# Expert hidden activation and its transposes split into two 256-column halves across the vector, scalar and tensor engines

A Trainium2 kernel in raw Bass, reviewed for correctness before it was run.

## The reference

~~~python
import math
import jax, jax.numpy as jnp
from jax import lax
import numpy as np
D_MODEL = 1024
BATCH = 1
SEQ = 256
DEPTH = 1
N_MEM = 256
N_HEADS_A = 8
HEAD_DIM_A = 64
WIDTH_A = N_HEADS_A * HEAD_DIM_A
DILATED_PATTERNS = ((128, 1), (512, 4), (2048, 16))
N_HEADS_B = 8
QK_NOPE_DIM = 64
QK_ROPE_DIM = 32
V_DIM_B = 64
WIDTH_B = N_HEADS_B * V_DIM_B
Q_LORA_RANK = 256
KV_LORA_RANK = 128
ROPE_THETA = 10000.0
MIX_WIDTH = WIDTH_A + WIDTH_B
IN_PROJ_WIDTH = 3 * WIDTH_A + Q_LORA_RANK + KV_LORA_RANK + QK_ROPE_DIM
NUM_BUCKETS = 32
MAX_DISTANCE = 1024
N_HEADS_MEM = 4
HEAD_DIM_MEM = D_MODEL // N_HEADS_MEM
N_EXPERTS = 32
TOP_K = 4
D_EXPERT = D_MODEL
SWIGLU_LIMIT = 7.0
SWIGLU_ALPHA = 1.702
EXPERT_BLOCK = 256
Q_BLOCK = 128
EPS = 1e-6
NEG_INF = -1e30
kernel_name = "hybrid_dilated_mla_moe_encoder"
def rmsnorm(x, g):
    xf = x.astype(jnp.float32)
    y = xf * lax.rsqrt(jnp.mean(xf * xf, axis=-1, keepdims=True) + EPS)
    return (y * g.astype(jnp.float32)).astype(x.dtype)
def rope_cos_sin(positions):
    inv_freq = ROPE_THETA ** (-jnp.arange(0, QK_ROPE_DIM, 2, dtype=jnp.float32) / QK_ROPE_DIM)
    ang = positions.astype(jnp.float32)[..., None] * inv_freq
    return jnp.cos(ang), jnp.sin(ang)
def apply_rope(x, cos, sin):
    x1, x2 = jnp.split(x.astype(jnp.float32), 2, axis=-1)
    return jnp.concatenate([x1 * cos - x2 * sin, x1 * sin + x2 * cos], axis=-1).astype(x.dtype)
def rel_bucket(rel):
    nb = NUM_BUCKETS // 2
    max_exact = nb // 2
    ret = (rel > 0).astype(jnp.int32) * nb
    n = jnp.abs(rel)
    nf = jnp.maximum(n, max_exact).astype(jnp.float32)
    large = max_exact + (jnp.log(nf / max_exact) / math.log(MAX_DISTANCE / max_exact)
                         * (nb - max_exact)).astype(jnp.int32)
    large = jnp.minimum(large, nb - 1)
    return ret + jnp.where(n < max_exact, n, large)
def dilated_attention(q, k, v, positions, rel_bias):
    b, s = q.shape[:2]
    n_blocks = s // Q_BLOCK
    scale = HEAD_DIM_A ** -0.5
    def block(i):
        q0 = i * Q_BLOCK
        qb = lax.dynamic_slice_in_dim(q, q0, Q_BLOCK, axis=1)
        qpos = lax.dynamic_slice_in_dim(positions, q0, Q_BLOCK, axis=1)
        qidx = q0 + jnp.arange(Q_BLOCK)
        outs, lses = [], []
        for window, dil in DILATED_PATTERNS:
            half = window // (2 * dil)
            offs = jnp.arange(-half, half + 1) * dil
            kidx = qidx[:, None] + offs[None, :]
            valid = (kidx >= 0) & (kidx < s)
            kidx = jnp.clip(kidx, 0, s - 1)
            kg = k[:, kidx]
            vg = v[:, kidx]
            rel = positions[:, kidx] - qpos[:, :, None]
            bias = rel_bias[rel_bucket(rel)]
            sc = (jnp.einsum('bqhd,bqkhd->bqkh', qb, kg).astype(jnp.float32) * scale
                  + bias.astype(jnp.float32))
            sc = jnp.where(valid[None, :, :, None], sc, NEG_INF)
            lse = jax.nn.logsumexp(sc, axis=2)
            p = jnp.exp(sc - lse[:, :, None, :])
            outs.append(jnp.einsum('bqkh,bqkhd->bqhd', p, vg.astype(jnp.float32)))
            lses.append(lse)
        wts = jax.nn.softmax(jnp.stack(lses, axis=0), axis=0)
        o = jnp.sum(wts[..., None] * jnp.stack(outs, axis=0), axis=0)
        return o.astype(q.dtype)
    o = lax.map(block, jnp.arange(n_blocks))
    return o.transpose(1, 0, 2, 3, 4).reshape(b, s, WIDTH_A)
def mla_attention(q_nope, q_pe, k_nope, k_pe, v):
    b, s = q_nope.shape[:2]
    nb = s // Q_BLOCK
    scale = (QK_NOPE_DIM + QK_ROPE_DIM) ** -0.5
    def to_blocks(t):
        return t.reshape(b, nb, Q_BLOCK, *t.shape[2:]).swapaxes(0, 1)
    def block(args):
        qn, qp = args
        sc = (jnp.einsum('bqhd,bkhd->bhqk', qn, k_nope)
              + jnp.einsum('bqhr,bkr->bhqk', qp, k_pe)).astype(jnp.float32) * scale
        p = jax.nn.softmax(sc, axis=-1)
        return jnp.einsum('bhqk,bkhd->bqhd', p.astype(v.dtype), v)
    o = lax.map(block, (to_blocks(q_nope), to_blocks(q_pe)))
    return o.swapaxes(0, 1).reshape(b, s, WIDTH_B)
def hybrid_mixer(xn, positions, cos, sin, w_in, g_q_a, w_q_b, g_kv_a, w_kv_b,
                 rel_bias, g_out_a, g_out_b, w_o):
    b, s, _ = xn.shape
    z = xn @ w_in
    cuts = [WIDTH_A, 2 * WIDTH_A, 3 * WIDTH_A, 3 * WIDTH_A + Q_LORA_RANK,
            3 * WIDTH_A + Q_LORA_RANK + KV_LORA_RANK]
    qa, ka, va, zq, zkv, zkpe = jnp.split(z, cuts, axis=-1)
    shp_a = (b, s, N_HEADS_A, HEAD_DIM_A)
    o_a = dilated_attention(qa.reshape(shp_a), ka.reshape(shp_a), va.reshape(shp_a),
                            positions, rel_bias)
    q = (rmsnorm(zq, g_q_a) @ w_q_b).reshape(b, s, N_HEADS_B, QK_NOPE_DIM + QK_ROPE_DIM)
    q_nope, q_pe = jnp.split(q, [QK_NOPE_DIM], axis=-1)
    q_pe = apply_rope(q_pe, cos[:, :, None, :], sin[:, :, None, :])
    kv = (rmsnorm(zkv, g_kv_a) @ w_kv_b).reshape(b, s, N_HEADS_B, QK_NOPE_DIM + V_DIM_B)
    k_nope, v_b = jnp.split(kv, [QK_NOPE_DIM], axis=-1)
    k_pe = apply_rope(zkpe, cos, sin)
    o_b = mla_attention(q_nope, q_pe, k_nope, k_pe, v_b)
    o = jnp.concatenate([rmsnorm(o_a, g_out_a), rmsnorm(o_b, g_out_b)], axis=-1)
    return o @ w_o
def memory_cross_attention(hn, mem, g_mem, w_mq, w_mkv, w_mo):
    b, s, _ = hn.shape
    m = mem.shape[1]
    q = (hn @ w_mq).reshape(b, s, N_HEADS_MEM, HEAD_DIM_MEM)
    kv = (rmsnorm(mem, g_mem) @ w_mkv).reshape(b, m, 2, N_HEADS_MEM, HEAD_DIM_MEM)
    k, v = kv[:, :, 0], kv[:, :, 1]
    sc = jnp.einsum('bqhd,bmhd->bhqm', q, k).astype(jnp.float32) * HEAD_DIM_MEM ** -0.5
    p = jax.nn.softmax(sc, axis=-1)
    o = jnp.einsum('bhqm,bmhd->bqhd', p.astype(v.dtype), v).reshape(b, s, D_MODEL)
    return o @ w_mo
def moe_ffn(hn, w_router, b_router, w_gate_up, b_gate_up, w_down, b_down):
    b, s, d = hn.shape
    t = b * s
    xt = hn.reshape(t, d)
    logits = (xt @ w_router + b_router).astype(jnp.float32)
    top_val, top_idx = lax.top_k(logits, TOP_K)
    gates = jax.nn.softmax(top_val, axis=-1)
    n_assign = t * TOP_K
    flat_e = top_idx.reshape(-1)
    order = jnp.argsort(flat_e)
    sorted_e = flat_e[order]
    sorted_tok = (order // TOP_K).astype(jnp.int32)
    counts = jnp.bincount(flat_e, length=N_EXPERTS)
    padded = ((counts + EXPERT_BLOCK - 1) // EXPERT_BLOCK) * EXPERT_BLOCK
    ends = jnp.cumsum(padded)
    pad_start = ends - padded
    start = jnp.cumsum(counts) - counts
    dest = pad_start[sorted_e] + (jnp.arange(n_assign) - start[sorted_e])
    n_blk = -(-n_assign // EXPERT_BLOCK) + N_EXPERTS
    m_pad = n_blk * EXPERT_BLOCK
    tok_buf = jnp.zeros((m_pad,), jnp.int32).at[dest].set(sorted_tok)
    gate_buf = jnp.zeros((m_pad,), xt.dtype).at[dest].set(
        gates.reshape(-1)[order].astype(xt.dtype))
    block_expert = jnp.clip(
        jnp.searchsorted(ends, jnp.arange(n_blk) * EXPERT_BLOCK, side='right'),
        0, N_EXPERTS - 1)
    def expert_block(args):
        e, tok = args
        xb = xt[tok]
        gu = xb @ w_gate_up[e] + b_gate_up[e]
        gate, up = jnp.split(gu, 2, axis=-1)
        gate = jnp.minimum(gate, SWIGLU_LIMIT)
        up = jnp.clip(up, -SWIGLU_LIMIT, SWIGLU_LIMIT)
        hmid = (up + 1.0) * (gate * jax.nn.sigmoid(SWIGLU_ALPHA * gate))
        return hmid @ w_down[e] + b_down[e]
    out = lax.map(expert_block, (block_expert, tok_buf.reshape(n_blk, EXPERT_BLOCK)))
    out = out.reshape(m_pad, d) * gate_buf[:, None]
    y = jnp.zeros((t, d), xt.dtype).at[tok_buf].add(out)
    return y.reshape(b, s, d)
def setup_inputs(seed: int = 0) -> dict:
    key = jax.random.key(seed)
    ks = jax.random.split(key, 32)
    f32 = jnp.float32
    L = DEPTH
    def nrm(k, shape, scale):
        return jax.random.normal(k, shape, f32) * scale
    def gain(k, shape):
        return 1.0 + 0.05 * jax.random.normal(k, shape, f32)
    x = nrm(ks[0], (BATCH, SEQ, D_MODEL), 1.0)
    mem = nrm(ks[1], (BATCH, N_MEM, D_MODEL), 1.0)
    positions = (jnp.arange(SEQ, dtype=jnp.int32)[None, :]
                 + jax.random.randint(ks[2], (BATCH, 1), 0, 1024, dtype=jnp.int32))
    return {
        "x": x,
        "mem": mem,
        "positions": positions,
        "g_mix": gain(ks[3], (L, D_MODEL)),
        "w_in": nrm(ks[4], (L, D_MODEL, IN_PROJ_WIDTH), D_MODEL ** -0.5),
        "g_q_a": gain(ks[5], (L, Q_LORA_RANK)),
        "w_q_b": nrm(ks[6], (L, Q_LORA_RANK, N_HEADS_B * (QK_NOPE_DIM + QK_ROPE_DIM)), Q_LORA_RANK ** -0.5),
        "g_kv_a": gain(ks[7], (L, KV_LORA_RANK)),
        "w_kv_b": nrm(ks[8], (L, KV_LORA_RANK, N_HEADS_B * (QK_NOPE_DIM + V_DIM_B)), KV_LORA_RANK ** -0.5),
        "rel_bias": nrm(ks[9], (NUM_BUCKETS, N_HEADS_A), 0.5),
        "g_out_a": gain(ks[10], (L, WIDTH_A)),
        "g_out_b": gain(ks[11], (L, WIDTH_B)),
        "w_o": nrm(ks[12], (L, MIX_WIDTH, D_MODEL), MIX_WIDTH ** -0.5),
        "g_xattn": gain(ks[13], (L, D_MODEL)),
        "g_mem": gain(ks[14], (L, D_MODEL)),
        "w_mq": nrm(ks[15], (L, D_MODEL, D_MODEL), D_MODEL ** -0.5),
        "w_mkv": nrm(ks[16], (L, D_MODEL, 2 * D_MODEL), D_MODEL ** -0.5),
        "w_mo": nrm(ks[17], (L, D_MODEL, D_MODEL), D_MODEL ** -0.5),
        "g_moe": gain(ks[18], (L, D_MODEL)),
        "w_router": nrm(ks[19], (L, D_MODEL, N_EXPERTS), D_MODEL ** -0.5),
        "b_router": nrm(ks[20], (L, N_EXPERTS), 0.01),
        "w_gate_up": nrm(ks[21], (L, N_EXPERTS, D_MODEL, 2 * D_EXPERT), D_MODEL ** -0.5),
        "b_gate_up": nrm(ks[22], (L, N_EXPERTS, 2 * D_EXPERT), 0.02),
        "w_down": nrm(ks[23], (L, N_EXPERTS, D_EXPERT, D_MODEL), D_EXPERT ** -0.5),
        "b_down": nrm(ks[24], (L, N_EXPERTS, D_MODEL), 0.02),
        "g_final": gain(ks[25], (D_MODEL,)),
    }
def reference(x, mem, positions, g_mix, w_in, g_q_a, w_q_b, g_kv_a, w_kv_b, rel_bias,
              g_out_a, g_out_b, w_o, g_xattn, g_mem, w_mq, w_mkv, w_mo, g_moe,
              w_router, b_router, w_gate_up, b_gate_up, w_down, b_down, g_final):
    cos, sin = rope_cos_sin(positions)
    h = x
    for l in range(DEPTH):
        h = h + hybrid_mixer(rmsnorm(h, g_mix[l]), positions, cos, sin, w_in[l], g_q_a[l],
                             w_q_b[l], g_kv_a[l], w_kv_b[l], rel_bias, g_out_a[l],
                             g_out_b[l], w_o[l])
        h = h + memory_cross_attention(rmsnorm(h, g_xattn[l]), mem, g_mem[l], w_mq[l],
                                       w_mkv[l], w_mo[l])
        h = h + moe_ffn(rmsnorm(h, g_moe[l]), w_router[l], b_router[l], w_gate_up[l],
                        b_gate_up[l], w_down[l], b_down[l])
    return rmsnorm(h, g_final)
_drawn_inputs = setup_inputs
def setup_inputs(seed=0):
    import zlib
    import numpy as np
    out = dict(_drawn_inputs(seed))
    spreads = {}
    factors = {'g_xattn': 3.959, 'g_mem': 2.746, 'b_gate_up': 6.829, 'b_down': 7.861, 'b_router': 3.597}
    for name, (base, spread) in spreads.items():
        noise = np.random.default_rng([zlib.crc32(name.encode()), seed]).standard_normal(out[name].shape)
        drawn = base * np.exp(spread * noise) if base else spread * noise
        out[name] = __import__('jax').numpy.asarray(drawn.astype(out[name].dtype))
    for name, factor in factors.items():
        out[name] = (out[name] * factor).astype(out[name].dtype)
    return out
~~~

## The kernel before

This version passed the check below.

Parts that the change does not touch are left out, as marked.

~~~python
import concourse.bass as bass
from concourse import mybir
from contextlib import ExitStack
import numpy as np
P = 128
D = 1024
SEQ = 256
TT = SEQ // P
KC = D // P
HEADS, DH = 8, 64
WA = HEADS * DH
QL, KVL = 256, 128
ROPE, NOPE = 32, 64
DQB = NOPE + ROPE
ZW = 3 * WA + QL + KVL + ROPE
ZN = ZW // 4
MH, MDH = 4, 256
NB = 32
NE, TOPK = 32, 4
BLK = 64
NOVF = SEQ * TOPK // BLK
NARROW, SMALL = NE - 1, 32
NITEM = NE + NOVF + 4
ROWS = 2
SLOT = ROWS * 2048
NGU, NDN = KC // ROWS, KC // (2 * ROWS)
NCH = NGU + NDN
NSLOT = 12
LEAD = 2
PAIRED = range(7, 27)
QUARTERED = (NSLOT, NSLOT + NGU)
HALVED = (9, 11, NSLOT + 1, NSLOT + NGU + 1)
LAST_UP, LAST_DOWN = (NE - 1) * NCH + NGU - 1, NE * NCH - 1
EPS = 1e-6
NORMS = ("x", "mem", "z", "o", "h", "h2", "f")
MEANS = {"x": 1, "mem": 2, "z": 3, "o": 4, "h": 5, "h2": 6, "f": 8}
SCALES = {"x": 1, "z": 2, "h": 3, "h2": 4, "f": 6}
BIG = 4096.0
LIMIT, ALPHA = 7.0, 1.702
PATTERNS = ((128, 1), (512, 4), (2048, 16))
LARGE = (8, 15, 27, 50, 91, 166, 305, 559)
FROM = list(range(8)) + list(LARGE)
ORDER = list(range(15, 0, -1)) + [0] + list(range(17, 32))
STEPS = [-1e9] + [1 - FROM[b + 1] for b in range(14, 0, -1)] + [0] + [FROM[b - 16] for b in range(17, 32)]
C_ID = 0
C_UP = C_ID + P
C_IOTA = C_UP + P
C_EXP = C_IOTA + SEQ
C_STEP = C_EXP + NE
C_FREQ = C_STEP + 1
C_MOD = C_FREQ + ROPE // 2
C_ITEM = C_MOD + NE
C_END = C_ITEM + NITEM
G_MIX, G_X, G_MEM, G_MOE, G_OUT, G_QA, G_KVA = 0, 8, 16, 24, 32, 40, 42
G_END = 43
FRONT = 64
EXTRA = 512
# ... lines 58 to 73 left out
def encoder_kernel(nc, x, xT, mem, memT, pos, pos_col, posk, consts, log_counts, w_in, w_q_b, w_kv_b, rel_cur, rel_prev, w_o,
# ... lines 75 to 78 left out
    ALU = mybir.AluOpType
    ACT = mybir.ActivationFunctionType
    X = mybir.AxisListType.X
    ctx = ExitStack()
    with ctx:
        def sb(name, cols, dt=f32):
            return ctx.enter_context(nc.sbuf_tensor(name, [P, cols], dt))
# ... lines 86 to 180 left out
        NL = 4
        NPAIR, NSET = HEADS, 3
# ... lines 183 to 192 left out
        quad = ctx.enter_context(nc.psum_tensor("quad", [P, 2048], f32))
        bank = [quad[:, 512 * i:512 * (i + 1)] for i in range(4)]
        y_banks = ctx.enter_context(nc.psum_tensor("y_banks", [P, 2048], f32))
# ... lines 196 to 213 left out
        S = {n: ctx.enter_context(nc.semaphore(n)) for n in names}
        ld_eighth = [ctx.enter_context(nc.semaphore(f"ld_eighth{k}")) for k in range(KC)]
        ld_mkv = [ctx.enter_context(nc.semaphore(f"ld_mkv{k}")) for k in range(KC)]
        ld_tail = {LAST_DOWN: ld_eighth[4:8]}
        ld_slot = [ctx.enter_context(nc.semaphore(f"ld_slot{i}")) for i in range(NSLOT)]
# ... lines 219 to 245 left out
        NU = 2 * HEADS * TT
# ... lines 247 to 255 left out
        PIECES = ((0, 0, 512), (1, 0, 512), (0, 512, 512), (1, 512, 256), (1, 768, 256))
        PIECE_BANKS = (0, 1, 6, 7, 6)
        piece_sum = [stats_of["h2"][i // 4 * 3][:, i % 4 + i // 4 * 3:i % 4 + i // 4 * 3 + 1] for i in range(5)]
        COLUMN_BANKS = (2, 4, 3, 5, 4)
        WO_BANKS = (0, 1, 2, 3, 6, 4, 5, 7)
        WO_ORDER = (0, 1, 4, 2, 3, 5, 6, 7)
        PV_BANKS = (6,) * (NPAIR - 1) + (7,)
# ... lines 263 to 394 left out
        def _(act):
# ... lines 396 to 421 left out
            def mem_columns(k):
# ... lines 423 to 426 left out
                act.activation(nT[:, k, :], memT_flat[:, k * SEQ:(k + 1) * SEQ], ACT.Copy,
                               scale=gain[:, G_MEM + k:G_MEM + k + 1]).then_inc(S["mT_ready"], 1)
            act.wait_ge(S["ld_memT"], 16)
            for k in range(KC - 2):
                mem_columns(k)
            act.wait_ge(S["rs_ready"], SCALES["x"])
            for i in range(0, 8, 2):
                act.wait_ge(S["z_mm"], i + 1)
                act.activation(z[:, i // 4, (i % 4) * ZN:(i % 4 + 1) * ZN], bank[i][:, 0:ZN], ACT.Copy,
                               scale=stats_of["x"][3][:, i // 4:i // 4 + 1]).then_inc(S["z_act"], 1)
                if i == 0:
                    mem_columns(KC - 2)
# ... lines 439 to 450 left out
            def mem_values_out(j, b):
                act.wait_ge(S["v_mm"], j + 1)
                t, n = divmod(j, 2)
                act.activation(v_mem[:, t, n * 512:(n + 1) * 512], bank[b][:, :], ACT.Copy,
                               scale=stats_of["mem"][3][:, t:t + 1]).then_inc(S["v_ready"], 1)
            mem_keys(0, 4)
            mem_keys(1, 5)
            act.wait_ge(S["rs_ready"], SCALES["z"])
            for j in range(4):
                act.wait_ge(S["qb_mm"], j + 1)
                t, n = divmod(j, 2)
                act.activation(qb[:, t, n * 384:(n + 1) * 384], bank[j][:, 0:384], ACT.Copy,
                               scale=stats_of["z"][3][:, t:t + 1]).then_inc(S["qb_ready"], 1)
            for j in range(2):
                act.wait_ge(S["aT_mm"], j + 1)
                act.activation(qT_a[:, 2 * j:2 * j + 2, :], spl(bank[j][:, :], 2), ACT.Copy,
                               scale=-DH ** -0.5).then_inc(S["qTa_ready"], 1)
            mem_keys(2, 4)
            mem_keys(3, 5)
# ... lines 470 to 472 left out
            for j in range(4):
                act.wait_ge(S["q96_mm"], j + 1)
                act.activation(qT96[0:DQB, 2 * j:2 * j + 2, :], spl(bank[j][0:DQB, :], 2), ACT.Copy,
                               scale=DQB ** -0.5).then_inc(S["q96_ready"], 1)
            for j in range(4):
                act.wait_ge(S["k96_mm"], j + 1)
                act.activation(kT96[0:DQB, 2 * j:2 * j + 2, :], spl(bank[4 + j][0:DQB, :], 2), ACT.Copy).then_inc(S["k96_ready"], 1)
            def exponentials(c):
# ... lines 481 to 483 left out
                for g in range(2):
                    for t in range(TT):
                        u = 4 * c + 2 * g + t
                        src = score[c % NSET][:, g, t, :] if c < 4 else score_banks[:, c % 2, g, t, :]
                        ins = act.activation(score[c % NSET][:, g, t, :], src, ACT.Exp, bias=nmax[:, u:u + 1],
                                             scale=-1.0 if c < 4 else 1.0, accum_out=den[:, u:u + 1])
                ins.then_inc(S["e_ready"], 1)
            def transposed(c):
# ... lines 492 to 495 left out
            def pair_out(c):
                act.wait_ge(S["pv_mm"], c + 1)
                o = bank[PV_BANKS[c]][:, 0:SEQ]
                act.activation(oT[:, c, :], o, ACT.Copy, scale=gain[:, G_OUT + c:G_OUT + c + 1]).then_inc(S["oT_ready"], 1)
                dst = square_s[:, c % 2, :] if c % 4 else square_sum[:, c // 4, :]
                if c >= 2 and (c - 2) % 4:
                    act.wait_ge(S["oss_pool"], sums_through(c - 2))
                act.activation(dst, o, ACT.Square).then_inc(S["osq_ready"], 1)
# ... lines 504 to 520 left out
            for j in range(4):
                act.wait_ge(S["qm_mm"], j + 1)
                act.activation(qT_m[:, 2 * j:2 * j + 2, :], spl(bank[4 + j][:, :], 2), ACT.Copy,
                               scale=MDH ** -0.5).then_inc(S["qm_ready"], 1)
            def mem_transposed(v):
                act.wait_ge(S["pmT_mm"], v + 1)
# ... lines 527 to 533 left out
            for u in range(MH * TT):
# ... lines 535 to 537 left out
                act.activation(prob_m[:, u % NL, :], bank[(0, 1, 6, 7)[u % 4]][:, 0:SEQ], ACT.Exp, bias=nm8[:, u:u + 1],
                               scale=stats_of["h"][3][:, u % TT:u % TT + 1],
                               accum_out=dn8[:, u:u + 1]).then_inc(S["em_ready"], 1)
                if u % TT == 1 and u >= 3:
                    mem_transposed(u // TT - 1)
                if u == 7:
# ... lines 544 to 548 left out
            def piece_squared(j):
                t, lo, n = PIECES[j]
                act.wait_ge(S["h2_ready"], j + 1)
                act.activation(bank[PIECE_BANKS[j]][:, 0:n], h[:, t, lo:lo + n], ACT.Square, scale=D ** -0.5,
                               accum_out=piece_sum[j]).then_inc(S["h2_sq"], 1)
            def token_root(t):
                act.wait_ge(S["ms_ready"], MEANS["h2"] + t)
                act.activation(stats_of["h2"][2][:, t:t + 1], stats_of["h2"][1][:, t:t + 1], ACT.Sqrt).then_inc(S["root_ready"], 1)
            for j in range(3):
                piece_squared(j)
            token_root(0)
            for j in range(3, 5):
                piece_squared(j)
            token_root(1)
            def gathered_copy(w):
                act.wait_ge(S["gathered"], w + 2)
                act.activation(xg_s, bank[2][:, :], ACT.Copy).then_inc(S["xg_copied"], 1)
            for t in range(TT):
                act.wait_ge(S["gate_in"], t + 1)
                act.activation(eg[:, t, :], top[:, t, 0:TOPK], ACT.Exp, bias=nmax0[:, t:t + 1],
                               accum_out=esum[:, t:t + 1])
                act.activation(ex[:, t, :], lg[:, t, :], ACT.Exp, bias=nmax0[:, t:t + 1]).then_inc(S["gate_e"], 1)
            for i in range(2):
                act.wait_ge(S["gathered"], i + 1)
                act.activation(xg_s[:, 256 * i:256 * (i + 1)], bank[2 + i][:, 0:256], ACT.Copy).then_inc(S["xg_copied"], 1)
            act.wait_ge(S["gtT_mm"], 1)
            act.activation(gT, bank[4][0:NE, 0:SEQ], ACT.Copy).then_inc(S["gtT_ready"], 1)
            act.wait_ge(S["gtT_ready"], 1)
            act.wait_ge(S["xg_ready"], 2)
            act.wait_ge(S["gsel_ready"], 1)
            for t in range(TT):
                for n in range(2):
                    ins = act.activation(bank[4 + 2 * t + n][:, :], h[:, t, n * 512:(n + 1) * 512], ACT.Copy)
            ins.then_inc(S["out_copied"], 1)
            act.wait_ge(S["counts_ready"], 2)
            items = act.value_load(items_i[0:1, :], min_val=NE, max_val=NITEM - 1)
            act.wait_ge(S["ends_ready"], 1)
            wide = act.value_load(end_i[0:1, NARROW - 1:NARROW], min_val=NARROW, max_val=NITEM - 1)
            def sigmoids(w):
                act.wait_ge(S["gate_ready"], w + 1)
                act.activation(sig_s, gate_s, ACT.Sigmoid, scale=ALPHA).then_inc(S["sig_ready"], 1)
            def rest_of_item(w):
                act.wait_ge(S["hid_mm"], w + 1)
                for i in range(2):
                    act.activation(hT[:, 256 * i:256 * (i + 1)], bank[2][:, 256 * i:256 * (i + 1)], ACT.Copy).then_inc(S["hid_ready"], 1)
                act.wait_ge(S["gsel_mm"], w + 1)
                act.wait_ge(S["scattered"], w + 1)
                act.activation(gsel, bank[2][:, 0:TT * P], ACT.Copy).then_inc(S["gsel_ready"], 1)
                act.wait_ge(S["chunks_used"], w * NCH + NCH)
                for i in range(2):
                    act.activation(o_s[:, 256 * i:256 * (i + 1)], bank[3][:, 256 * i:256 * (i + 1)],
                                   ACT.Copy).then_inc(S["out_copied"], 1)
            with act.Fori(0, wide) as w:
                sigmoids(w)
                gathered_copy(w + 1)
                rest_of_item(w)
            with act.Fori(wide, items) as w:
                gathered_copy(w + 1)
                sigmoids(w)
                rest_of_item(w)
            fetch_table(4, ACT.Sqrt)
            ss, ms, y0, rs = stats_of["f"]
            act.wait_ge(S["y_done"], 1)
            act.activation(spare[:, 0:512], bank[4][:, :], ACT.Square, scale=D ** -0.5,
                           accum_out=ss[:, 0:1]).then_inc(S["f_sq"], 1)
            act.wait_ge(S["y_done"], 2)
            act.activation(col_area(0, D), y_banks[:, D:2 * D], ACT.Square, scale=D ** -0.5,
                           accum_out=ss[:, 2:3]).then_inc(S["f_sq"], 1)
            root("f", 2)
            for n, gained in ((0, "f_scaled"), (1, "fin_pool")):
                act.wait_ge(S[gained], 2 - n)
                if n == 0:
                    act.wait_ge(S["rs_ready"], SCALES["f"])
                act.activation(h[:, 0, n * 512:(n + 1) * 512], h[:, 0, n * 512:(n + 1) * 512], ACT.Copy,
                               scale=rs[:, 0:1]).then_inc(S["fin_act"], 1)
        @block.gpsimd
        def _(pool):
            pool.wait_ge(S["mem_row_out"], 1)
# ... lines 627 to 651 left out
        def _(dve):
# ... lines 653 to 677 left out
            for k in range(KC):
                if k == 1:
                    dve.wait_ge(S["ld_xT_lo"], 16)
                if k == KC // 2:
                    dve.wait_ge(S["ld_xT_hi"], 16)
                dve.tensor_scalar(nT[:, k, :], nT[:, k, :], gain[:, G_MIX + k:G_MIX + k + 1], None, ALU.mult).then_inc(S["xT_ready"], 1)
            dve.wait_ge(S["x_sq"], 2)
            mean_square("x", 2, D)
# ... lines 686 to 699 left out
            for t in range(TT):
                link(dve.tensor_scalar(ang[:, t * half:(t + 1) * half], cst[:, C_FREQ:C_FREQ + half],
                                       poscol[:, t:t + 1], None, ALU.mult))
            magic = 12582912.0
            link(dve.tensor_scalar(cnt_t, ang, float(1 / (2 * np.pi)), magic, ALU.mult, ALU.add))
# ... lines 705 to 731 left out
            for i in range(1, 8, 2):
                dve.wait_ge(S["z_mm"], i + 1)
                dve.tensor_scalar(z[:, i // 4, (i % 4) * ZN:(i % 4 + 1) * ZN], bank[i][:, 0:ZN],
                                  stats_of["x"][3][:, i // 4:i // 4 + 1], None, ALU.mult).then_inc(S["z_vec"], 1)
            dve.wait_ge(S["zT_mm"], 1)
            with_gain(znT[:, 0:2, :], spl(bank[6][:, :], 2), G_QA, 2, SEQ).then_inc(S["zT_ready"], 1)
# ... lines 738 to 773 left out
            for j in range(4):
# ... lines 775 to 780 left out
                dve.tensor_scalar(kd[:, 4 * n:4 * n + 4, 0:NOPE], src[:, :, 0:NOPE], r, None, ALU.mult)
                dve.tensor_scalar(vd[:, 4 * n:4 * n + 4, :], src[:, :, NOPE:NOPE + DH], r, None, ALU.mult).then_inc(S["kvb_ready"], 1)
            for j in range(2):
                dve.wait_ge(S["aT_mm"], 3 + j)
# ... lines 785 to 811 left out
            def score_maxima(c):
                dve.wait_ge(S["s_mm"], c + 1)
                dve.tensor_reduce(nmax[:, 4 * c:4 * c + 4], score_banks[:, c % 2, :, :, :].rearrange("p g t k -> p (g t) k"),
                                  X, ALU.max, negate=True).then_inc(S["s_read"], 1)
            def normalise(c):
                dve.wait_ge(S["e_ready"], c + 1)
# ... lines 818 to 911 left out
            def top_experts(t):
                dve.wait_ge(S["rt_mm"], t + 1)
                link(dve.scalar_tensor_tensor(lg[:, t, :], bank[t][:, 0:NE], stats_of["h2"][3][:, t:t + 1], brow, ALU.mult,
                                              ALU.add))
                link(dve.max(top[:, t, :], lg[:, t, :]))
                link(dve.max_index(topi[:, t, :], top[:, t, :], lg[:, t, :]))
                link(dve.tensor_tensor(oh[t], over(cst[:, C_EXP:C_EXP + NE].unsqueeze(1), [P, TOPK, NE]),
                                       over(topi[:, t, 0:TOPK].unsqueeze(2), [P, TOPK, NE]), ALU.is_equal))
                dve.tensor_reduce(mask_bf[:, t, :], oh[t].rearrange("p j e -> p e j"), X, ALU.max).then_inc(S["mask_ready"], 1)
                dve.wait_ge(S["mask_ready"], t + 1)
                dve.tensor_scalar(nmax0[:, t:t + 1], top[:, t, 0:1], -1.0, None, ALU.mult).then_inc(S["gate_in"], 1)
                link(dve.tensor_scalar(unset[:, t, :], mask_bf[:, t, :], BIG, -BIG, ALU.mult, ALU.add))
            def places(t):
                dve.wait_ge(S["rank_mm"], t + 1)
                link(dve.tensor_tensor(place_e[:, t, :], bank[(7, 4)[t]][:, 0:NE], unset[:, t, :], ALU.add))
            def choose(e, off, tiles=range(TT)):
                for t in tiles:
                    dve.tensor_scalar(pick[:, t, :], cst[:, bass.ds(off + C_IOTA, BLK)], place_e[:, t, bass.ds(e, 1)],
                                      stats_of["h2"][3][:, t:t + 1], ALU.is_equal, ALU.mult).then_inc(S["pick_ready"], 1)
            def choose_bias(e):
                dve.tensor_copy(bsel[0:96, :], over(cst[0:96, bass.ds(e + C_MOD, 1)], [96, BLK])).then_inc(S["bsel_ready"], 1)
            def columns_out(src, c, n):
                halves = gain[:, G_MOE:G_MOE + KC].rearrange("p (n c) -> p c n", n=2)[:, c:c + n, :]
                cols = [a[:, c * P:(c + n) * P].rearrange("p (c n s) -> p c n s", c=n, n=2) for a in (xgT, src)]
                dve.tensor_tensor(cols[0], cols[1], over(halves.unsqueeze(3), [P, n, 2, BLK]), ALU.mult).then_inc(S["xg_ready"], 1)
            def gathered_out(w):
                dve.wait_ge(S["xgT_mm"], w + 2)
# ... lines 939 to 959 left out
            cnt = bank[4][:, NE:2 * NE]
            link(dve.tensor_scalar(extra, cnt, float(BLK), None, ALU.is_gt))
            for m in range(2, SEQ // BLK):
                link(dve.scalar_tensor_tensor(extra, cnt, float(m * BLK), extra, ALU.is_gt, ALU.add))
            dve.tensor_copy(last_cnt, cnt[:, NARROW:NE])
            dve.tensor_copy(last0_i, extra[:, 0:1])
            dve.tensor_scalar(first_i, extra[:, 0:1], 1.0, None, ALU.add).then_inc(S["counts_ready"], 1)
            dve.wait_ge(S["gate_e"], 2)
            link(dve.reciprocal(ersum, esum))
# ... lines 969 to 975 left out
            own = extra[:, NARROW:NE]
            link(dve.tensor_scalar(own, last_cnt, 1.0 / SMALL, -0.5 - 0.5 / SMALL, ALU.mult, ALU.add))
            link(dve.tensor_scalar(own, own, magic, None, ALU.add))
            link(dve.tensor_scalar(own, own, -magic, 0.0, ALU.add, ALU.max))
            link(dve.tensor_reduce(total_f, extra, X, ALU.add))
            dve.tensor_scalar(items_i, total_f, float(NE), None, ALU.add).then_inc(S["counts_ready"], 1)
            link(dve.tensor_scalar(cum, extra, 1.0, None, ALU.add))
            a, b = cum, cum2
            for s in (1, 2, 4, 8, 16):
# ... lines 985 to 988 left out
            dve.tensor_copy(end_i, ends)
            dve.tensor_scalar(last_i, ends, -1.0, None, ALU.add).then_inc(S["ends_ready"], 1)
            item = cst[:, C_ITEM:C_ITEM + NITEM]
            def item_table(lo, n):
                full, it, part = [P, n, NE], item[:, lo:lo + n], ge_ends[:, 0:n, :]
                eid, beg = eid_f[:, lo:lo + n], beg_f[:, lo:lo + n]
                link(dve.tensor_tensor(part, over(it.unsqueeze(2), full), over(ends.unsqueeze(1), full), ALU.is_ge))
                link(dve.tensor_reduce(eid, part, X, ALU.add))
                link(dve.tensor_tensor(part, part, over(ends.unsqueeze(1), full), ALU.mult))
                link(dve.tensor_reduce(beg, part, X, ALU.max))
                dve.tensor_scalar(eid_i[:, lo:lo + n], eid, float(NE - 1), None, ALU.min)
                link(dve.tensor_tensor(beg, it, beg, ALU.subtract))
                rows = rows_f[:, 0:n]
                link(dve.tensor_scalar(rows, eid, float(NARROW), 1.0, ALU.is_lt, ALU.add))
                link(dve.scalar_tensor_tensor(off_i[:, lo:lo + n], beg, float(SMALL), rows, ALU.mult, ALU.mult))
            def place_gates(w, block):
                copies = P // block
                e_now = dve.value_load(eid_i[0:1, bass.ds(w, 1)], min_val=0, max_val=NE - 1)
                off_now = dve.value_load(off_i[0:1, bass.ds(w, 1)], min_val=0, max_val=SEQ - block)
                for t in range(TT):
                    ins = dve.tensor_scalar(gtok[:, t, :].rearrange("p (n s) -> p n s", n=copies),
                                            over(cst[:, bass.ds(off_now + C_IOTA, block)].unsqueeze(1), [P, copies, block]),
                                            place_e[:, t, bass.ds(e_now, 1)], gates_e[:, t, bass.ds(e_now, 1)], ALU.is_equal,
                                            ALU.mult)
                ins.then_inc(S["gtok_ready"], 1)
            def choose_next(w):
                nxt = w + 1
                e_nxt = dve.value_load(eid_i[0:1, bass.ds(nxt, 1)], min_val=0, max_val=NE - 1)
                off_nxt = dve.value_load(off_i[0:1, bass.ds(nxt, 1)], min_val=0, max_val=SEQ - SMALL)
                dve.wait_ge(S["gathered"], w + 2)
                choose(e_nxt, off_nxt)
                dve.wait_ge(S["chunks_used"], w * NCH + 1)
                choose_bias(e_nxt)
            def activated(w, block):
                n = 2 * block
                gate_in, up_in = bank[0][0:n, :], bank[1][:, :] if block == BLK else bank[0][n:2 * n, :]
                gate, up, sig, hid = gate_s[0:n, :], up_s[0:n, :], sig_s[0:n, :], h_s[0:n, :]
                dve.wait_ge(S["chunks_used"], w * NCH + NGU)
                dve.tensor_scalar(gate, gate_in, LIMIT, None, ALU.min).then_inc(S["gate_ready"], 1)
                dve.tensor_scalar(up, up_in, LIMIT, -LIMIT, ALU.min, ALU.max).then_inc(S["up_ready"], 1)
                dve.wait_ge(S["gate_ready"], w + 1)
                dve.wait_ge(S["up_ready"], w + 1)
                dve.scalar_tensor_tensor(up, up, 1.0, gate, ALU.add, ALU.mult).then_inc(S["gu_ready"], 1)
                dve.wait_ge(S["sig_ready"], w + 1)
                dve.wait_ge(S["gu_ready"], w + 1)
                dve.tensor_tensor(hid, up, sig, ALU.mult).then_inc(S["hmid_ready"], 1)
            def whole_item(w, block=BLK):
                choose_next(w)
                activated(w, block)
                gathered_out(w + 1)
                place_gates(w, block)
            item_table(0, 4)
            dve.wait_ge(S["counts_ready"], 2)
            items = dve.value_load(items_i[0:1, :], min_val=NE, max_val=NITEM - 1)
            whole_item(0)
            dve.wait_ge(S["gsel_mm"], 1)
            for lo, n in ((4, 12), (16, 16), (32, 16), (48, 4)):
                item_table(lo, n)
            wide = dve.value_load(end_i[0:1, NARROW - 1:NARROW], min_val=NARROW, max_val=NITEM - 1)
            with dve.Fori(1, wide) as w:
                whole_item(w)
            with dve.Fori(wide, items) as w:
                whole_item(w, SMALL)
            ss, ms, y0, rs = stats_of["f"]
            def out_scaled(t, n):
                dve.scalar_tensor_tensor(h[:, t, n * 512:(n + 1) * 512], bank[4 + 2 * t + n][:, :], rs[:, t:t + 1],
                                         g_row[:, n * 512:(n + 1) * 512], ALU.mult, ALU.mult).then_inc(S["fin_ready"], 1)
            ss4 = ss[:, 0:4].rearrange("p (t n) -> p t n", n=2)
            dve.memset(ss[:, 3:4], 0.0)
            dve.wait_ge(S["ld_wr"], 32)
            dve.wait_ge(S["y_done"], 1)
            link(dve.tensor_copy(h[:, 0, 512:D], bank[5][:, :]))
            dve.tensor_tensor_reduce(spare[:, 512:D], h[:, 0, 512:D], bank[5][:, :], 1.0 / D, 0.0, ALU.mult, ALU.add,
                                     ss[:, 1:2]).then_inc(S["f_scaled"], 1)
            dve.wait_ge(S["f_sq"], 1)
            dve.tensor_tensor(h[:, 0, 0:512], bank[4][:, :], g_row[:, 0:512], ALU.mult).then_inc(S["f_scaled"], 1)
            dve.wait_ge(S["f_scaled"], 2)
            dve.wait_ge(S["f_sq"], 2)
            dve.scalar_tensor_tensor(ms[:, 0:2], ss4[:, :, 0], EPS, ss4[:, :, 1], ALU.add, ALU.add).then_inc(S["ms_ready"], 1)
# ... lines 1068 to 1071 left out
        def _(pe):
# ... lines 1073 to 1076 left out
            for k in range(KC):
                pe.wait_ge(S["xT_ready"], k + 1)
                pe.wait_ge(ld_eighth[k], 16)
                for t, n in ([(t, n) for n in range(4) for t in range(TT)] if k == 0 else
                             [(t, n) for t in range(TT) for n in range(4)]):
                    if k == 0 and (t, n) == (0, 2):
                        pe.wait_ge(S["ld_half"], 16)
                    ins = mm(bank[4 * t + n][:, 0:ZN], nT[:, k, t * P:(t + 1) * P], win(k, n * ZN, ZN),
# ... lines 1085 to 1090 left out
            def latent_columns():
                pe.wait_ge(S["z_act"], 4)
                pe.wait_ge(S["z_vec"], 4)
                for c in range(3):
                    for t in range(TT):
                        ins = pe.transpose(bank[6 + c // 2][:, c % 2 * SEQ + t * P:c % 2 * SEQ + (t + 1) * P],
                                           z[:, t, 3 * WA + c * P:3 * WA + (c + 1) * P], ident)
                ins.then_inc(S["zT_mm"], 1)
            def memory_row():
                pe.wait_ge(S["mem_rs"], 1)
                for t in range(TT):
                    ins = mm(bank[0][:, t * P:(t + 1) * P], over(stats_of["mem"][3][:, t:t + 1], [P, P]), ident,
                             start=True, stop=True)
                ins.then_inc(S["mem_row"], 1)
# ... lines 1105 to 1376 left out
            def columns(i):
                t, lo, n = PIECES[i]
                pe.wait_ge(S["h2_ready"], i + 1)
                for c in range(n // P):
                    ins = pe.transpose(bank[COLUMN_BANKS[i]][:, c * P:(c + 1) * P], h[:, t, lo + c * P:lo + (c + 1) * P], ident)
                ins.then_inc(S["h3T_mm"], 1)
            def router(t, ks):
# ... lines 1384 to 1409 left out
            def first_gather(t, i):
                for n in range(2):
                    lo = n * 512 + i * 256
                    ins = mm(bank[2 + i][n * BLK:(n + 1) * BLK, 0:256], pick[:, t, :], h[:, t, lo:lo + 256],
                             start=(t == 0), stop=(t == TT - 1))
                return ins
# ... lines 1416 to 1430 left out
            def gather():
                for t in range(TT):
                    for n in range(2):
                        ins = mm(bank[2][n * BLK:(n + 1) * BLK, :], pick[:, t, :], h[:, t, n * 512:(n + 1) * 512],
                                 start=(t == 0), stop=(t == TT - 1))
                ins.then_inc(S["gathered"], 1)
            def gathered_columns(w):
                pe.wait_ge(S["xg_copied"], w + 2)
                for c in range(4):
                    ins = pe.transpose(bank[3][:, c * P:(c + 1) * P], xg_s[:, c * P:(c + 1) * P], ident)
                ins.then_inc(S["xgT_mm"], 1)
            def scatter():
                for t in range(TT):
                    for n in range(2):
                        lo = n * BLK
                        ins = mm(bank[4 + 2 * t + n][:, :], gsel[lo:lo + BLK, t * P:(t + 1) * P], o_s[lo:lo + BLK, :],
                                 start=False, stop=False, skip_group_check=True)
                return ins
            def last_scatter(t, i):
                a, b = 256 * i, 256 * (i + 1)
                for n in range(2):
                    lo = n * BLK
                    ins = mm(bank[4 + 2 * t + n][:, a:b], gsel[lo:lo + BLK, t * P:(t + 1) * P], o_s[lo:lo + BLK, a:b],
                             start=False, stop=True, skip_group_check=True)
                return ins
            def hidden_rows(n, block):
                b, lo = divmod(n * block, P)
                return bank[b][lo:lo + block, :]
            def biases(w, block=BLK):
                pe.wait_ge(S["bsel_ready"], w + 1)
                for n in range(4):
                    mm(hidden_rows(n, block), bsel[0:96, 0:block], bgu[0:96, n * 512:(n + 1) * 512], start=True, stop=False)
            def chunk_in(j):
                if pair_second(j):
                    j -= 1
                if j not in ld_tail:
                    pe.wait_ge(ld_slot[j % NSLOT], 16 * (loads_before(j) + pieces(j)))
            def quarter_in(j, q):
                if j in ld_tail:
                    pe.wait_ge(ld_tail[j][q], 32)
            def item(w, j, block=BLK):
                pe.wait_ge(S["xg_ready"], w + 1)
                for k in range(KC):
                    if k == 2:
                        pe.wait_ge(S["xg_ready"], w + 2)
                    if k % ROWS == 0:
                        chunk_in(j + k // ROWS)
                    for n in range(4):
                        if n % 2 == 0:
                            quarter_in(j + k // ROWS, k % ROWS * 2 + n // 2)
                        lo = k % 4 * P + k // 4 * BLK
                        ins = mm(hidden_rows(n, block), xgT[:, lo:lo + block],
                                 up_rows(j, k)[:, n * 512:(n + 1) * 512], start=False, stop=(k == KC - 1))
                        if j < LEAD * NCH and n % 2 and 2 * (k % ROWS) + n // 2 < 3:
                            ins.then_inc(S["parts_used"], 1)
                    if k % ROWS == ROWS - 1:
                        ins.then_inc(S["chunks_used"], 1)
                    if block == SMALL:
                        between(w, k)
                if block == BLK:
                    ahead_of_activations(w)
                pe.wait_ge(S["hmid_ready"], w + 1)
                for c in range(4):
                    ins = pe.transpose(bank[2][:, c * P:(c + 1) * P], h_s[:, c * P:(c + 1) * P], ident)
                ins.then_inc(S["hid_mm"], 1)
                biases(w + 1, block)
                pe.wait_ge(S["xg_ready"], w + 3)
                down(w, j, block)
            def ahead_of_activations(w):
                pe.wait_ge(S["gsel_ready"], w + 1)
                pe.wait_ge(S["pick_ready"], w * TT + 2 * TT)
                pe.wait_ge(S["out_copied"], w * 2 + 1)
                gather()
                scatter().then_inc(S["scattered"], 1)
                gathered_columns(w + 1)
            def between(w, k):
                if k == 1:
                    pe.wait_ge(S["gsel_ready"], w + 1)
                    pe.wait_ge(S["pick_ready"], w * TT + 2 * TT)
                    gather()
                if k == 3:
                    pe.wait_ge(S["out_copied"], w * 2 + 1)
                    scatter().then_inc(S["scattered"], 1)
                if k == 5:
                    gathered_columns(w + 1)
            def down(w, j, block):
                for f in range(KC):
                    if f in (0, 2):
                        pe.wait_ge(S["hid_ready"], w * 2 + (f // 2 + 1))
                    if f == KC - 2:
                        pe.wait_ge(S["gtok_ready"], w + 1)
                        for t in range(TT):
                            ins = pe.transpose(bank[2][:, t * P:(t + 1) * P],
                                               gtok[:, t, :], ident)
                        ins.then_inc(S["gsel_mm"], 1)
                    if f % (2 * ROWS) == 0:
                        chunk_in(j + NGU + f // (2 * ROWS))
                    quarter_in(j + NGU + f // (2 * ROWS), f % (2 * ROWS))
                    lo, sums = f % 4 * P + f // 4 * block, BLK // block
                    lhs = hT[:, lo:lo + block]
                    for n in range(2):
                        row = n * BLK + f % sums * block
                        ins = mm(bank[3][row:row + block, :], lhs,
                                 down_rows(j, f)[:, n * 512:(n + 1) * 512], start=(f < sums), stop=(f >= KC - sums))
                    if j < LEAD * NCH and f % (2 * ROWS) < 2 * ROWS - 1:
                        ins.then_inc(S["parts_used"], 1)
                    if f % (2 * ROWS) == 2 * ROWS - 1:
                        ins.then_inc(S["chunks_used"], 1)
            def end_of(e):
                return pe.value_load(end_i[0:1, e:e + 1], min_val=1, max_val=NITEM - 1)
            biases(0)
            pe.wait_ge(S["pick_ready"], 2)
            first_gather(1, 0).then_inc(S["gathered"], 1)
            first_gather(1, 1).then_inc(S["gathered"], 1)
            pe.wait_ge(S["counts_ready"], 1)
            zeros_in(4)
            for i in range(2):
                pe.wait_ge(S["xg_copied"], i + 1)
                for c in range(2 * i, 2 * i + 2):
                    lo = 256 + c % 2 * P
                    ins = pe.transpose(bank[2 + i][:, lo:lo + P], xg_s[:, c * P:(c + 1) * P], ident)
                ins.then_inc(S["xgT_mm"], 1)
            pe.wait_ge(S["gates_ready"], 2)
            for t in range(TT):
                ins = mm(bank[4][0:NE, t * P:(t + 1) * P], gates_e[:, t, :], ident, start=False, stop=False,
                         skip_group_check=True)
            ins.then_inc(S["gtT_mm"], 1)
# ... lines 1558 to 1569 left out
            for e in range(1, NE):
                if e == NE // 2:
                    down_biases()
                if e == NARROW:
                    for n in range(4):
                        mm(hidden_rows(n, BLK), up_bf[0:96, 0:BLK], bgu[0:96, n * 512:(n + 1) * 512], start=False, stop=True)
                    biases(end_of(e - 1), SMALL)
                with pe.Fori(end_of(e - 1), end_of(e)) as w:
                    item(w, e * NCH, BLK if e < NARROW else SMALL)
            items = end_of(NE - 1)
            pe.wait_ge(S["gsel_ready"], items + 1)
# ... lines 1581 to 1586 left out
def kernel(x, mem, positions, g_mix, w_in, g_q_a, w_q_b, g_kv_a, w_kv_b, rel_bias, g_out_a, g_out_b, w_o,
# ... lines 1588 to 1609 left out
    ins = {
# ... lines 1611 to 1614 left out
        "rel_cur": np.tile(rel_cur, (P // NB, 1)), "rel_prev": np.tile(rel_prev, (P // NB, 1)),
# ... lines 1616 to 1621 left out
    for name, a in ins.items():
        a = np.ascontiguousarray(a)
        arrays[f"in_{name}"] = a
        args.append(nc.dram_tensor(f"in_{name}", a.shape, mybir.dt.from_np(a.dtype), kind="ExternalInput").ap())
    args.append(nc.dram_tensor("out", (SEQ, D), mybir.dt.float32, kind="ExternalOutput").ap())
# ... lines 1627 to 1630 left out
~~~

## The change

The change pipelines the SwiGLU stage of each expert item. VectorE clamps, combines and multiplies one 256-column half at a time, ScalarE computes the sigmoid per half, and TensorE transposes each half of `h_s` as soon as it is ready. For narrow items the second pair of transposes moves inside the down projection, after its first step, so that bias preloading and the first down matmuls overlap the second half of the activation. The semaphores `gate_ready`, `up_ready`, `gu_ready`, `sig_ready`, `hmid_ready` and `hid_mm` now count two per item.

~~~diff
--- before.py
+++ after.py
@@ -584,13 +584,15 @@
             items = act.value_load(items_i[0:1, :], min_val=NE, max_val=NITEM - 1)
             act.wait_ge(S["ends_ready"], 1)
             wide = act.value_load(end_i[0:1, NARROW - 1:NARROW], min_val=NARROW, max_val=NITEM - 1)
             def sigmoids(w):
-                act.wait_ge(S["gate_ready"], w + 1)
-                act.activation(sig_s, gate_s, ACT.Sigmoid, scale=ALPHA).then_inc(S["sig_ready"], 1)
+                for i in range(2):
+                    lo, hi = 256 * i, 256 * (i + 1)
+                    act.wait_ge(S["gate_ready"], w * 2 + (i + 1))
+                    act.activation(sig_s[:, lo:hi], gate_s[:, lo:hi], ACT.Sigmoid, scale=ALPHA).then_inc(S["sig_ready"], 1)
             def rest_of_item(w):
-                act.wait_ge(S["hid_mm"], w + 1)
                 for i in range(2):
+                    act.wait_ge(S["hid_mm"], w * 2 + (i + 1))
                     act.activation(hT[:, 256 * i:256 * (i + 1)], bank[2][:, 256 * i:256 * (i + 1)], ACT.Copy).then_inc(S["hid_ready"], 1)
                 act.wait_ge(S["gsel_mm"], w + 1)
                 act.wait_ge(S["scattered"], w + 1)
                 act.activation(gsel, bank[2][:, 0:TT * P], ACT.Copy).then_inc(S["gsel_ready"], 1)
@@ -1021,18 +1023,20 @@
                 choose_bias(e_nxt)
             def activated(w, block):
                 n = 2 * block
                 gate_in, up_in = bank[0][0:n, :], bank[1][:, :] if block == BLK else bank[0][n:2 * n, :]
-                gate, up, sig, hid = gate_s[0:n, :], up_s[0:n, :], sig_s[0:n, :], h_s[0:n, :]
                 dve.wait_ge(S["chunks_used"], w * NCH + NGU)
-                dve.tensor_scalar(gate, gate_in, LIMIT, None, ALU.min).then_inc(S["gate_ready"], 1)
-                dve.tensor_scalar(up, up_in, LIMIT, -LIMIT, ALU.min, ALU.max).then_inc(S["up_ready"], 1)
-                dve.wait_ge(S["gate_ready"], w + 1)
-                dve.wait_ge(S["up_ready"], w + 1)
-                dve.scalar_tensor_tensor(up, up, 1.0, gate, ALU.add, ALU.mult).then_inc(S["gu_ready"], 1)
-                dve.wait_ge(S["sig_ready"], w + 1)
-                dve.wait_ge(S["gu_ready"], w + 1)
-                dve.tensor_tensor(hid, up, sig, ALU.mult).then_inc(S["hmid_ready"], 1)
+                for i in range(2):
+                    lo, hi = 256 * i, 256 * (i + 1)
+                    gate, up, sig, hid = gate_s[0:n, lo:hi], up_s[0:n, lo:hi], sig_s[0:n, lo:hi], h_s[0:n, lo:hi]
+                    dve.tensor_scalar(gate, gate_in[:, lo:hi], LIMIT, None, ALU.min).then_inc(S["gate_ready"], 1)
+                    dve.tensor_scalar(up, up_in[:, lo:hi], LIMIT, -LIMIT, ALU.min, ALU.max).then_inc(S["up_ready"], 1)
+                    dve.wait_ge(S["gate_ready"], w * 2 + (i + 1))
+                    dve.wait_ge(S["up_ready"], w * 2 + (i + 1))
+                    dve.scalar_tensor_tensor(up, up, 1.0, gate, ALU.add, ALU.mult).then_inc(S["gu_ready"], 1)
+                    dve.wait_ge(S["sig_ready"], w * 2 + (i + 1))
+                    dve.wait_ge(S["gu_ready"], w * 2 + (i + 1))
+                    dve.tensor_tensor(hid, up, sig, ALU.mult).then_inc(S["hmid_ready"], 1)
             def whole_item(w, block=BLK):
                 choose_next(w)
                 activated(w, block)
                 gathered_out(w + 1)
@@ -1488,15 +1492,19 @@
                     if block == SMALL:
                         between(w, k)
                 if block == BLK:
                     ahead_of_activations(w)
-                pe.wait_ge(S["hmid_ready"], w + 1)
-                for c in range(4):
-                    ins = pe.transpose(bank[2][:, c * P:(c + 1) * P], h_s[:, c * P:(c + 1) * P], ident)
-                ins.then_inc(S["hid_mm"], 1)
+                hidden_columns(w, 0)
+                if block == BLK:
+                    hidden_columns(w, 1)
                 biases(w + 1, block)
                 pe.wait_ge(S["xg_ready"], w + 3)
                 down(w, j, block)
+            def hidden_columns(w, i):
+                pe.wait_ge(S["hmid_ready"], w * 2 + (i + 1))
+                for c in (2 * i, 2 * i + 1):
+                    ins = pe.transpose(bank[2][:, c * P:(c + 1) * P], h_s[:, c * P:(c + 1) * P], ident)
+                ins.then_inc(S["hid_mm"], 1)
             def ahead_of_activations(w):
                 pe.wait_ge(S["gsel_ready"], w + 1)
                 pe.wait_ge(S["pick_ready"], w * TT + 2 * TT)
                 pe.wait_ge(S["out_copied"], w * 2 + 1)
@@ -1514,8 +1522,10 @@
                 if k == 5:
                     gathered_columns(w + 1)
             def down(w, j, block):
                 for f in range(KC):
+                    if f == 1 and block == SMALL:
+                        hidden_columns(w, 1)
                     if f in (0, 2):
                         pe.wait_ge(S["hid_ready"], w * 2 + (f // 2 + 1))
                     if f == KC - 2:
                         pe.wait_ge(S["gtok_ready"], w + 1)
~~~

## The check

The check is the build for the chip, then a run in the instruction-level simulator with its race detector on. The run must end, and the outputs must be finite and agree with the reference within bounds. The ways it can end:

A. it passes
B. a data race: two accesses to the same memory (SBUF, PSUM or DRAM) that nothing orders, a PSUM bank conflict among them
C. a semaphore race: a wait that different increments can meet, or an increment or clear that is not ordered with a wait and can change what the wait sees
D. deadlock or hang: instructions wait on each other for ever, whether the build finds the cycle, the simulator stops, or the run times out
E. NaN or inf turns up in an output or on the way
F. wrong values: finite, but they differ from the reference by more than the check allows
G. a read of memory that was never written or still holds another tile's data, or an access out of bounds
H. the build refuses the kernel: no space, an operand or instruction that the hardware rules do not allow, or a check of the builder such as low-precision accumulation
I. the chip stops the program with an error

## The review, before the run

**Bank 0, narrow items (least trust).** With `block == SMALL`, `n` is 64. `gate_in` is `bank[0][0:64, :]` and `up_in` is `bank[0][64:128, :]`. `hidden_rows(n, 32)` gives bank 0, rows 32n to 32n+32, so the next item's `biases(w + 1, block)` writes all 128 rows and all 512 columns of bank 0 with `start=True`.

Before the change, PE reached that call after `hmid_ready >= w + 1`. That came after every VectorE read of bank 0. Now the narrow path runs `hidden_columns(w, 0)`, which waits only for `hmid_ready >= 2w + 1`, and then goes straight to `biases`.

At that count VectorE has finished only columns 0:256. The `i = 1` pass still has to read `gate_in[:, 256:512]` and `up_in[:, 256:512]`. The waits PE meets before its write are these:
- `bsel_ready` is met by `choose_bias` inside `choose_next(w)`, before `activated` starts.
- `xg_ready, w + 3` stands after `biases`.
- `hmid_ready >= 2w + 2` is now inside `down`, at `f == 1`, also after `biases`.

So nothing orders the bias matmuls after the second-half reads. The accesses also overlap in time. PE has only two 128-column transposes to do, while VectorE has two 256-column PSUM reads to do. The same bytes are read and overwritten, so the second-half gate and up values can become the next item's biases. This path always runs: expert 31 has at least one item in `Fori(end_of(30), end_of(31))`.

**Bank 2, wide items.** `hidden_columns(w, 0)` increments `hid_mm`, and ScalarE may then read `bank[2][:, 0:256]`. PE next waits for `hmid_ready >= 2w + 2` and transposes into `bank[2][:, 256:512]`. That wait follows VectorE's second half, which depends on the sigmoids and not on ScalarE's copy of the first half.

The columns are disjoint but bank and quadrants are the same. The Trainium skill's PSUM page counts a TensorE write against a ScalarE read there as a collision, whatever the columns. In time the copy would probably finish first, but no semaphore says so. The narrow path does order this pair, because `f == 0` waits for `hid_ready >= 2w + 1` before the transposes at `f == 1`.

**Bank 0/1, wide items.** Safe: `hidden_columns(w, 1)` runs before `biases`, so all VectorE reads are done.

**Counts.** Each item gives two increments of `gate_ready`, `up_ready`, `gu_ready`, `sig_ready`, `hmid_ready` and `hid_mm`. The waits use `w * 2 + (i + 1)`. Each semaphore has one incrementing engine, in order, and no visible consumer keeps the old count.

**Deadlock.** VectorE half 1 needs only sigmoid half 0 to start, and its last multiply needs sigmoid half 1. ScalarE's second sigmoid needs only VectorE. In the narrow path, `f == 0` needs the first `hT` copy, which stands behind both sigmoids and waits for `hid_mm` at 2w + 1. PE then issues the second pair at `f == 1`, and `f == 2` waits for its copy. There is no cycle.

**SBUF reuse.** `gate_s`, `up_s`, `sig_s` and `h_s` halves are disjoint. The next item's writes come after `chunks_used` of that item, which follows PE's transposes. In `hT`, `f` 0 and 1 read columns below 256, and `f == 2` waits for the second half. Safe.

**Later bank 2 use.** The `gtok` transposes at `f == KC - 2` come after `hid_ready >= 2w + 2`. Safe.

**Bank 3.** The transposes at `f == 1` go to bank 2 and do not disturb the down accumulation. Safe.

**Shapes and numerics.** Slices are even 256-column halves with the same dtypes and formulas. The stale upper rows in narrow items were already there. The local functions are all defined before `item` is called.

Chances: A 4%, B 88%, C 2%, D 1%, E 0.5%, F 3%, G 0.5%, H 1%, I 0%.

Forecast: B.

## The result

The version failed with a data race.

~~~text
PsumBankConflict: PSUM bank conflict (core 0): Activation READ(quad) and the earlier PE WRITE(quad) both use PSUM bank 2, partitions 0-31, and nothing orders them: the earlier instruction is PE instruction #804 and engine Activation is only synchronized with PE instructions through #802. Two engines may not access one 2048-byte PSUM bank within the same 32-partition quadrant at the same time, reads included and whether or not their bytes overlap (here partitions 0-127 on PE and 0-127 on Activation): the bank is one single-ported RAM per partition and the hardware does not arbitrate. On trn2 the NEFF runs to completion and NRT reports TRAINIUM_NC_ERROR_TYPE_PSUM_COLLISION (NRT_EXEC_COMPLETED_WITH_ERR, code 1004), a colliding read can return corrupted data and a colliding Activation or DVE write is mostly dropped; measured for every pairing of a PE write, an Activation read or write and a DVE read or write in one block, clean across quadrants and across banks. Order the two with a semaphore wait, or put them on different banks. (neuron-cc's scheduler fences such pairs, in a pass concourse does not run; Tile serializes the accesses to each PSUM bank.)
Prior Instruction I-3614 :  PE Matmult out=[dt.float32@quad_set+1408:[[2048, 128], [1, 128]]] in=[dt.float32@cst_set:[[645, 128], [1, 128]], dt.float32@work_set+4544:[[4672, 128], [1, 128]]] start_tensor_calc=True stop_tensor_calc=True is_transpose=True tile_size=(128, 128) tile_position=(0, 0)  update:S[hid_mm]++1
Current Instruction I-1317 : ACT Activation wait:S[hid_mm]>=R[Activation_tmp_1304] out=[dt.float32@work_set+576:[[4672, 128], [1, 256]]] in=[dt.float32@quad_set+1024:[[2048, 128], [1, 256]], 0, 1, 0] func=ActivationFunctionType.Copy  update:S[hid_ready]++1
~~~

## The repair

A later version passed the same check. Against the failing version:

~~~diff
--- before.py
+++ after.py
@@ -583,37 +583,37 @@
             act.wait_ge(S["counts_ready"], 2)
             items = act.value_load(items_i[0:1, :], min_val=NE, max_val=NITEM - 1)
             act.wait_ge(S["ends_ready"], 1)
             wide = act.value_load(end_i[0:1, NARROW - 1:NARROW], min_val=NARROW, max_val=NITEM - 1)
             def sigmoids(w):
                 for i in range(2):
                     lo, hi = 256 * i, 256 * (i + 1)
                     act.wait_ge(S["gate_ready"], w * 2 + (i + 1))
                     act.activation(sig_s[:, lo:hi], gate_s[:, lo:hi], ACT.Sigmoid, scale=ALPHA).then_inc(S["sig_ready"], 1)
-            def rest_of_item(w):
+            def rest_of_item(w, block):
                 for i in range(2):
-                    act.wait_ge(S["hid_mm"], w * 2 + (i + 1))
+                    act.wait_ge(S["hid_mm"], w * 2 + (2 if block == BLK else i + 1))
                     act.activation(hT[:, 256 * i:256 * (i + 1)], bank[2][:, 256 * i:256 * (i + 1)], ACT.Copy).then_inc(S["hid_ready"], 1)
                 act.wait_ge(S["gsel_mm"], w + 1)
                 act.wait_ge(S["scattered"], w + 1)
                 act.activation(gsel, bank[2][:, 0:TT * P], ACT.Copy).then_inc(S["gsel_ready"], 1)
                 act.wait_ge(S["chunks_used"], w * NCH + NCH)
                 for i in range(2):
                     act.activation(o_s[:, 256 * i:256 * (i + 1)], bank[3][:, 256 * i:256 * (i + 1)],
                                    ACT.Copy).then_inc(S["out_copied"], 1)
             with act.Fori(0, wide) as w:
                 sigmoids(w)
                 gathered_copy(w + 1)
-                rest_of_item(w)
+                rest_of_item(w, BLK)
             with act.Fori(wide, items) as w:
                 gathered_copy(w + 1)
                 sigmoids(w)
-                rest_of_item(w)
+                rest_of_item(w, SMALL)
             fetch_table(4, ACT.Sqrt)
             ss, ms, y0, rs = stats_of["f"]
             act.wait_ge(S["y_done"], 1)
             act.activation(spare[:, 0:512], bank[4][:, :], ACT.Square, scale=D ** -0.5,
                            accum_out=ss[:, 0:1]).then_inc(S["f_sq"], 1)
             act.wait_ge(S["y_done"], 2)
             act.activation(col_area(0, D), y_banks[:, D:2 * D], ACT.Square, scale=D ** -0.5,
                            accum_out=ss[:, 2:3]).then_inc(S["f_sq"], 1)
             root("f", 2)
@@ -1490,19 +1490,19 @@
                     if k % ROWS == ROWS - 1:
                         ins.then_inc(S["chunks_used"], 1)
                     if block == SMALL:
                         between(w, k)
                 if block == BLK:
                     ahead_of_activations(w)
                 hidden_columns(w, 0)
                 if block == BLK:
                     hidden_columns(w, 1)
-                biases(w + 1, block)
+                    biases(w + 1, block)
                 pe.wait_ge(S["xg_ready"], w + 3)
                 down(w, j, block)
             def hidden_columns(w, i):
                 pe.wait_ge(S["hmid_ready"], w * 2 + (i + 1))
                 for c in (2 * i, 2 * i + 1):
                     ins = pe.transpose(bank[2][:, c * P:(c + 1) * P], h_s[:, c * P:(c + 1) * P], ident)
                 ins.then_inc(S["hid_mm"], 1)
             def ahead_of_activations(w):
                 pe.wait_ge(S["gsel_ready"], w + 1)
@@ -1517,20 +1517,21 @@
                     pe.wait_ge(S["pick_ready"], w * TT + 2 * TT)
                     gather()
                 if k == 3:
                     pe.wait_ge(S["out_copied"], w * 2 + 1)
                     scatter().then_inc(S["scattered"], 1)
                 if k == 5:
                     gathered_columns(w + 1)
             def down(w, j, block):
                 for f in range(KC):
-                    if f == 1 and block == SMALL:
+                    if f == 2 and block == SMALL:
                         hidden_columns(w, 1)
+                        biases(w + 1, block)
                     if f in (0, 2):
                         pe.wait_ge(S["hid_ready"], w * 2 + (f // 2 + 1))
                     if f == KC - 2:
                         pe.wait_ge(S["gtok_ready"], w + 1)
                         for t in range(TT):
                             ins = pe.transpose(bank[2][:, t * P:(t + 1) * P],
                                                gtok[:, t, :], ident)
                         ins.then_inc(S["gsel_mm"], 1)
                     if f % (2 * ROWS) == 0:
~~~

## Which parts matter

Each of these was run through the same check:

- only the part of the repair at lines 1499 to 1499 (from `biases(w + 1, block)`) of the failing version: failed with a data race, as before
- only the part of the repair at lines 1526 to 1528 (from `if f == 1 and block == SMALL:`) of the failing version: failed with a data race, as before
- the repair without its part at lines 1526 to 1528 (from `if f == 1 and block == SMALL:`) of the failing version: passed the check

## Why

**The fault.** The tool names bank 2 of `quad` in an item that takes the wide path. The ScalarE read starts at `quad_set+1024` and is 256 columns wide. That is the `i = 0` copy `act.activation(hT[:, 256 * i:256 * (i + 1)], bank[2][:, 256 * i:256 * (i + 1)], ACT.Copy)`. The PE write starts at `quad_set+1408`, and 1408 - 1024 = 384, so it is the transpose with `c = 3`, the last of `hidden_columns(w, 1)`. It carries the second `hid_mm` increment of the item.

Before the change, all four transposes came before the single increment, and ScalarE waited for it once. The change lets the first copy go at `hid_mm >= w * 2 + 1`, which covers `c = 0` and `c = 1` only.

In code order, a wide item on PE runs `hidden_columns(w, 0)`, then `hidden_columns(w, 1)`. Between the two stands only a wait for `hmid_ready >= w * 2 + 2`. That count depends on VectorE and on the second sigmoid. ScalarE issues that sigmoid before the copy, so the wait never implies that the copy is done.

Neither direction is ordered. This fits "only synchronized with PE instructions through #802" against a write at #804: #802 would be `c = 1` and #804 `c = 3`. The halves use different columns, but the rule is per bank and quadrant.

The narrow path does not have this pair open. There the second pair of transposes stands at `f == 1`, after `f == 0` has waited for `hid_ready >= w * 2 + 1`.

**The repair.** The line that removes the message is `act.wait_ge(S["hid_mm"], w * 2 + (2 if block == BLK else i + 1))`, with the new `block` argument of `rest_of_item`. On wide items ScalarE again starts its first copy only after both pairs of transposes. This is a real cure. It gives up overlapping the copy with the second pair on wide items.

The runs of parts agree. Moving `biases(w + 1, block)` under `if block == BLK:` alone still failed. The change at lines 1526 to 1528 alone still failed. The ScalarE part together with the move under `if` passed. The ScalarE part alone was not run.

**The other lines.** They concern a second hazard that the message does not mention. On a narrow item the failing version called `biases(w + 1, block)` right after `hidden_columns(w, 0)`. VectorE could then still be reading columns 256 to 511 of bank 0. Taking that call out of the narrow path removes the hazard. The repair issues it again in `down`, after `hidden_columns(w, 1)` has waited for `hmid_ready >= w * 2 + 2`. Wide items come first, so the run stopped before any narrow item. No run shows the checker objecting to this second pair.

Moving the second pair from `f == 1` to `f == 2` was not needed to pass.

**What is not settled.** The combination that passed left out the next bias load on narrow items altogether. That does no harm if expert 31 has one narrow item, because the code before its loop loads that item's biases. With a second narrow item, `start=False` matmuls would add to the previous item's sums. The pass therefore does not show that the bias call can be dropped. The number of narrow items in the run is not shown.

## On a chip

It can do harm on a chip: the Trainium skill's PSUM page reports that a TensorE write and a ScalarE read that meet in one bank and quadrant raise a collision error and mostly return wrong data to the reader, even at disjoint columns. The code makes the two close in time on wide items, but whether they overlap on a given trip is not shown.

## The review in hindsight

The letter was right, and the reported pair is the one under the review's heading "Bank 2, wide items". That part noted that no semaphore orders the copy against the second pair of transposes, and that disjoint columns do not help.

The ranking was the flaw: the review put the narrow bank 0 hazard first and played this one down with "In time the copy would probably finish first". That was assumed, and the code points the other way. On a wide item ScalarE runs `sigmoids(w)` and then `gathered_copy(w + 1)`, and PE waits for that copy in `gathered_columns(w + 1)` before it reaches `hidden_columns(w, 0)`. Both sigmoids are therefore already done. Only VectorE's last steps of the second half can hold PE back, so the second pair follows the first closely.

The review also did not use the fact that wide items run before narrow ones, which puts the bank 2 pair first. The bank 0 reasoning holds on the code and the repair moves that call, but no run reported it.

## What to carry to other kernels

When a wait that covered a whole PSUM bank is split into halves, ask whether the producer may now write the second half while the consumer reads the first. Disjoint columns of one bank and quadrant are still a conflict, so order the two by semaphore or use different banks. Check each path through shared helper code separately: here one path had a consumer-to-producer wait between the halves and the other did not. When a part of a repair can be left out and the check still passes, ask whether the check's input exercises that part.
